# A change to a kernel

A Trainium2 kernel in Tile. Each change is traced through the code before it is run; then its result is given, and at the end why.

## The inputs

From the reference program:

~~~python
D_MODEL = 1024
BATCH = 1
SEQ = 256
DEPTH = 1
MEM_LEN = 256
EPS = 1e-6
FOX_HEADS = 8
FOX_HEAD_DIM = 64
FOX_WIDTH = FOX_HEADS * FOX_HEAD_DIM
FOX_BLOCK = 128
FORGET_BIAS_INIT = 3.0
GLA_HEADS = 4
GLA_KEY_DIM = 64
GLA_VAL_DIM = 128
GLA_QK_WIDTH = GLA_HEADS * GLA_KEY_DIM
GLA_V_WIDTH = GLA_HEADS * GLA_VAL_DIM
GLA_GATE_RANK = 16
GLA_GATE_TAU = 16.0
GLA_CHUNK = 64
MIX_WIDTH = FOX_WIDTH + GLA_V_WIDTH
IN_WIDTHS = (FOX_WIDTH, FOX_WIDTH, FOX_WIDTH, FOX_HEADS, GLA_QK_WIDTH, GLA_QK_WIDTH, GLA_V_WIDTH, GLA_V_WIDTH, GLA_GATE_RANK)
IN_PROJ_WIDTH = 3096
X_HEADS = 4
X_HEAD_DIM = 128
X_WIDTH = X_HEADS * X_HEAD_DIM
N_GROUPS = 4
EXPERTS_PER_GROUP = 4
N_EXPERTS = N_GROUPS * EXPERTS_PER_GROUP
TOP_K = 2
D_EXPERT = 512
MOE_BLOCK = 128
RESID_SCALE = 0.5
DEPTH_2 = 2
N_MIXERS = 3
GRID_W = 64
Q_BLOCK = 128
D_FF = 2816
FFN_RES = 0.5
DIFF_HEAD_DIM = 64
DIFF_HEADS = D_MODEL // (2 * DIFF_HEAD_DIM)
ROPE_THETA = 500000.0
ROPE_DIMS = DIFF_HEAD_DIM // 4
NA_WIN_H = 8
def setup_inputs(seed=0):
    out = dict(first_inputs(seed))
    for name, value in second_inputs(seed + 1).items():
        if name != "x":
            out[name + "_2"] = value
    return out
def setup_inputs(seed=0):
    import zlib
    import numpy as np
    out = dict(_drawn_inputs(seed))
    spreads = {}
    factors = {'mem_norm': 5.818,
     'b_alpha': 3.219,
     'fox_out_gain': 2.744,
     'gla_out_gain': 4.023,
     'cross_norm': 8.0,
     'moe_norm': 2.809,
     'b_router_group': 4.709,
     'b_router_expert': 4.803,
     'na_rpb_2': 2.717}
    for name, (base, spread) in spreads.items():
        noise = np.random.default_rng([zlib.crc32(name.encode()), seed]).standard_normal(out[name].shape)
        drawn = base * np.exp(spread * noise) if base else spread * noise
        out[name] = jnp.asarray(drawn.astype(out[name].dtype))
    for name, factor in factors.items():
        out[name] = (out[name] * factor).astype(out[name].dtype)
    return out
~~~

## The kernel

This version passes the check below. Parts that the changes do not touch are left out, as marked.

~~~python
from contextlib import ExitStack
import numpy as np
import concourse.bass as bass
import concourse.tile as tile
from concourse import mybir
F32 = mybir.dt.float32
I32 = mybir.dt.int32
U8 = mybir.dt.uint8
F32R = mybir.dt.float32r
AF = mybir.ActivationFunctionType
OP = mybir.AluOpType
AX = mybir.AxisListType
PSUM = bass.MemoryType.PSUM
D = 1024
NT = 2
HALVES = [slice(0, 512), slice(512, 1024)]
KT = 8
# ... lines 18 to 24 left out
RAW = ["extra"] * 5 + ["raw"] * 3 + ["wh", "wl"] * 3 + ["xth", "xtl"]
EARLY = ["xn", "gain"]
NOSYNC = mybir.DependencyInfo(mybir.DependencyClass.NoSync, mybir.DependencyReason.DATA)
class X:
    def __init__(self, net, by_tokens=False):
        self.net, self.p = net, net.parts()
        if by_tokens:
            self.h = [p.rearrange("p a b -> p (a b)").rearrange("p (t d) -> p t d", t=NT) for p in net.parts()]
        self.third = lambda: None
        self.r, self.hg = net.small.tile([128, NT], F32, tag="xr", name="xr"), []
    def rows(self):
        net, nc = self.net, self.net.nc
        ps = net.bank([256])
        for t in range(NT):
            d = net.base.tile([128, 128], F32, tag="diag", name="diag")
            ins = nc.gpsimd.tensor_scalar(out=d, in0=net.ident, scalar1=self.r[:, t:t + 1], scalar2=None, op0=OP.mult)
            net.after(ins, self.last)
            nc.tensor.matmul(ps[:, t * 128:(t + 1) * 128], lhsT=net.ones, rhs=d, start=True, stop=True)
        rows = net.base.tile([128, 320], F32, tag="rows", name="rows")[:, 0:256]
        nc.scalar.activation(out=rows, in_=ps, func=AF.Copy)
        return rows
class Net:
    def __init__(self, ctx, tc, a):
        self.tc, self.nc, self.a = tc, tc.nc, a
        self.extra, self.chunks, self.held = None, 0, None
        p = lambda name, bufs, **k: ctx.enter_context(tc.tile_pool(name=name, bufs=bufs, **k))
        self.const = p("const", 1)
        self.wraw = p("wraw", 3)
        self.whl = p("whl", 3)
        self.base = p("base", 2)
        self.small = p("small", 4)
        self.ps_acc = p("ps_acc", 4, space=PSUM)
        self.ps_mm = p("ps_mm", 4, space=PSUM)
        nc = self.nc
        self.ident = self.const.tile([128, 128], F32, name="ident")
        nc.sync.dma_start(out=self.ident, in_=a["c_ident"])
        self.ones = self.const.tile([128, 128], F32, name="ones")
        nc.vector.memset(self.ones, 1.0)
    def bank(self, shape):
        return self.ps_mm.tile([128] + shape, F32, tag="mm", name="bank")
    def wide(self, shape=[512]):
        return [self.ps_acc.tile([128] + shape, F32, tag="acc", name="acc") for _ in range(2)]
    def acc(self):
        return [self.wide() for _ in range(NT)]
    def bcast(self, row):
        n = row.shape[1]
        t = self.base.tile([128, D], F32, tag="gain", name="gain")[:, 0:n]
        self.nc.sync.dma_start(out=t, in_=row.partition_broadcast(128))
# ... lines 73 to 84 stand in the diff
            hi, lo = (self.whl.tile([128, n], F32R, tag="w" + c, name="w" + c) for c in "hl")
        for c in range(0, n, 512):
            q = slice(c, c + 512)
            nc.scalar.activation(out=hi[:, q], in_=raw[:, q], func=AF.Copy)
            last = nc.vector.tensor_tensor(out=lo[:, q], in0=raw[:, q], in1=hi[:, q].bitcast(F32), op=OP.subtract)
        self.held = last.ins.name
        return hi, lo
    def split(self, hi, lo, src):
        self.nc.scalar.activation(out=hi, in_=src, func=AF.Copy)
        self.nc.vector.tensor_tensor(out=lo, in0=src, in1=hi.bitcast(F32), op=OP.subtract)
    def rstd(self, ss, n, d, scale=1.0, out=None, post=None):
        eng = self.nc.gpsimd
        m, y, t, q, r = self.rstd_tiles(n)
        def affine(o, i, mul, add):
            eng.tensor_scalar(out=o, in0=i, scalar1=mul, scalar2=add, op0=OP.mult, op1=OP.add)
        def product(o, *by):
            i = by[0]
            for v in by[1:]:
                self.last = eng.tensor_tensor(out=o, in0=i, in1=v, op=OP.mult)
                i = o
        affine(m, ss, 0.5 / d, 0.5 * EPS)
        affine(y, m.bitcast(I32), -0.5, GUESS)
        y = y.bitcast(F32)
        product(t, y, y, m)
        affine(t, t, -1.0, 1.5)
        product(r, y, t)
        product(t, r, r, m)
        affine(q, t, 1.5 * scale, -2.5 * scale)
        product(q, q, t)
        eng.tensor_scalar(out=q, in0=q, scalar1=1.875 * scale, scalar2=None, op0=OP.add)
        out = r if out is None else out
        product(out, r, q, *([] if post is None else [post]))
# ... lines 117 to 119 left out
    def rstd1(self, sums, scale=1.0, out=None, late=None, by=None):
        eng = self.nc.gpsimd
        m, y, t, q, r = self.rstd_tiles(1)
        def op(o, i, by, to, mul=OP.mult, add=OP.add):
            return eng.tensor_scalar(out=o, in0=i, scalar1=by, scalar2=to, op0=mul, op1=add)
        pre = 0.5 / D
        if late is not None:
            pre = self.small.tile([128, 1], F32, tag="pre", name="pre")
            op(pre, late, late, 0.5 / D, add=OP.mult)
# ... lines 129 to 137 left out
        out = r if out is None else out
        by = late if by is None else by
        self.last = op(out, r, q, by, add=OP.bypass if by is None else OP.mult)
        return out
    def norms_both(self, x, hs, after=None):
        ss = self.small.tile([128, NT], F32, tag="ssb", name="ssb")
        for t in range(NT):
            self.sumsq(hs[t], ss[:, t:t + 1])
            if after is not None:
                self.tc.add_manual_dep(self.squared.ins, after, NOSYNC, reason="can wait for the first products")
        self.rstd(ss, NT, D, out=x.r)
        x.last = self.last
    def sumsq(self, src, ss=None):
        nc = self.nc
        if ss is None:
            ss = self.small.tile([128, 1], F32, tag="ss", name="ss", bufs=8)
        junk = self.base.tile([128, D], F32, tag="junk", name="junk", bufs=1)[:, 0:src.shape[-1]]
        self.squared = nc.scalar.activation(out=junk, in_=src, func=AF.Square, accum_out=ss)
# ... lines 156 to 158 left out
    def transpose_half(self, xn, x, t, half):
# ... lines 160 to 165 left out
        self.split(x[0][:, q, s], x[1][:, q, s], tp)
    def enter(self, x, t, h, g):
        hg = self.base.tile([128, D], F32, tag="xn", name="hg")
        x.hg.append(hg)
        for cs in HALVES:
            self.nc.vector.tensor_tensor(out=hg[:, cs], in0=h[:, cs], in1=g[:, cs], op=OP.mult)
        return lambda: self.turn(hg, x, t)
    def turn(self, hg, x, t):
        for c in range(2):
            self.transpose_half(hg, x.p, t, c)
    def norms(self, x, t, h, late=None, by=None):
        self.rstd1([self.sumsq(h)], out=x.r[:, t:t + 1], late=late, by=by)
        x.last = self.last
    def leave(self, hs, ys, post, g, late, at):
        nc, w = self.nc, self.work
        x = X(self, self.moe_next) if g.shape[0] == 128 else None
        if x is not None:
            hg = x.hg = [self.base.tile([128, D], F32, tag="xn", name="hg") for _ in range(NT)]
        if post is not None:
            gain, scale, by = post
            if x is not None:
                for t in range(NT):
                    nc.vector.tensor_tensor(out=hg[t], in0=hs[t], in1=g, op=OP.mult)
                nc.vector.tensor_tensor(out=g, in0=gain, in1=g, op=OP.mult)
        def close(t):
            h, y = hs[t], ys[t]
            if post is None:
                for c, cs in enumerate(HALVES):
                    nc.vector.tensor_tensor(out=h[:, cs], in0=h[:, cs], in1=y[c], op=OP.add)
                    if x is not None:
                        nc.vector.tensor_tensor(out=hg[t][:, cs], in0=h[:, cs], in1=g[:, cs], op=OP.mult)
                return lambda: None
            f = self.rstd1([self.sumsq(v) for v in y], scale, late=None if by is None else by.r[:, t:t + 1])
            made = []
            for by_, tag in [(g, "ygg"), (gain, "yg")] if x is not None else [(gain, "yg")]:
                v = w.tile([128, D], F32, tag=tag, name=tag, bufs=1)
                for c, cs in enumerate(HALVES):
                    nc.vector.tensor_tensor(out=v[:, cs], in0=y[c], in1=by_[:, cs], op=OP.mult)
                made.append(v)
            last = None
            if x is not None:
                for cs in HALVES:
                    last = nc.vector.scalar_tensor_tensor(out=hg[t][:, cs], in0=made[0][:, cs], scalar=f, in1=hg[t][:, cs], op0=OP.mult, op1=OP.add)
            def rest():
                for cs in HALVES:
                    ins = nc.vector.scalar_tensor_tensor(out=h[:, cs], in0=made[-1][:, cs], scalar=f, in1=h[:, cs], op0=OP.mult, op1=OP.add)
                    if last is not None:
                        self.after(ins, last)
            return rest
        def out(t, rest):
            rest()
            if x is not None:
                self.norms(x, t, hs[t])
                return
            for cs in HALVES:
                nc.sync.dma_start(out=g[t * 128:(t + 1) * 128, cs], in_=hs[t][:, cs])
        rest = close(0)
        for n, piece in enumerate(late):
            for c in range(2):
                if x is not None and at[c] == n:
                    self.transpose_half(hg[0], x.p, 0, c)
            piece()
        if x is None:
# ... lines 229 to 233 left out
        def second():
            self.turn(hg[1], x, 1)
            out(1, last)
        x.second = second
# ... lines 238 to 240 left out
    def mm3(self, out, w, x, first, last):
        nc = self.nc
        nc.tensor.matmul(out, lhsT=w[0], rhs=x[0], start=first, stop=False)
        nc.tensor.matmul(out, lhsT=w[0], rhs=x[1], start=False, stop=False)
        nc.tensor.matmul(out, lhsT=w[1], rhs=x[0], start=False, stop=last)
    def ffn(self, x, hs, i, which, nxt):
# ... lines 247 to 251 left out
        def load(m):
            if m not in ups:
                ups[m] = [w.rearrange("p (k j c) -> p k j c", k=KT, j=2) for w in self.weights(gu[m])]
        def load_down(m):
            if m not in downs:
                dn = [w.rearrange("p (k c) -> p k c", k=2) for w in self.weights(wd[m // 2], 2)]
                downs[m], downs[m + 1] = ([w[:, j, :] for w in dn] for j in range(2))
        def u_parts():
            return [self.work.tile([128, 256], F32R, tag="u" + c, name="u" + c, bufs=5) for c in "hl"]
# ... lines 261 to 268 left out
        def first(m, t):
# ... lines 270 to 279 left out
            def turn():
                tp = self.bank([128])
                nc.tensor.transpose(tp, u, self.ident)
                self.split(us[m][0][:, ts], us[m][1][:, ts], tp)
            if pending:
                pending.pop()()
            pending.append(turn)
        for t in range(NT):
            for m in range(lead):
                if t == 0 and m == lead - 1:
                    x.second()
                first(m, t)
            if t == 0:
                x.third()
        rows = x.rows()
        g1 = self.bcast(self.a["norm_g"][i, 1 if which == 1 else 5:][0:1])
        g2 = self.gain(nxt)
        for m in range(lead, MF):
# ... lines 298 to 304 left out
            nc.vector.tensor_tensor(out=s, in0=ps[:, 0, :], in1=rows, op=OP.mult)
# ... lines 306 to 309 left out
            self.split(us[m][0], us[m][1], u)
# ... lines 311 to 316 left out
        return self.finish(hs, ys, (g1, 0.5, x), g2, down, range(MF - tail, MF), range(MF - tail, MF), us[MF - 1][0][:, 0:1].bitcast(F32))
# ... lines 318 to 320 left out
    def finish(self, hs, ys, post, g, product, first, second, seen=None, at=(3, 4), whole=False):
        if self.next_func is not None and seen is not None:
            self.ready(self.next_func, seen)
        first, second = list(first), list(second)
        for ms in (first[:-1], first[-1:]):
# ... lines 326 to 328 left out
        n = (len(second) + 1) // 2
        late = [(c, ms) for c in range(2) for ms in (second[:n], second[n:])]
# ... lines 331 to 333 left out
        return self.leave(hs, ys, post, g, late + [lambda: None], at)
    def weights4(self, srcs, k, stage=None):
        out = []
        for src in srcs:
            wh, wl = (w.rearrange("p (k c) -> p k c", k=k) for w in self.weights(src, stage))
            out += [(wh[:, j, :], wl[:, j, :]) for j in range(k)]
        return out
    def by_tokens(self, x, w, t):
# ... lines 342 to 344 left out
        ps = self.bank([w[0][0].shape[-1]])
# ... lines 346 to 348 left out
    def lead_tm(self, x, chunks, put, lead=3):
        w = {}
        def one(c, t):
            if c not in w:
                w[c] = self.weights(chunks[c])
            put(c, t, self.by_tokens(x, w[c], t))
        for t in range(NT):
            for c in range(lead):
                if t == 0 and c == lead - 1:
                    x.second()
# ... lines 359 to 367 left out
        wh, wl = (v.rearrange("p (k j c) -> p k j c", k=KT, j=n) for v in w)
# ... lines 369 to 372 left out
    def out_rows(self, ys, t, y, k, w, first, last, halves):
        ts = slice(t * 128, (t + 1) * 128)
        for c in halves:
            cs = HALVES[c]
            self.mm3(ys[t][c], (y[0][:, k, ts], y[1][:, k, ts]), (w[0][:, cs], w[1][:, cs]), first, last)
    def neighborhood(self, x, hs, nxt):
        nc, a = self.nc, self.a
        v = self.work.tile([128, NT, D], F32, tag="v", name="v", bufs=1)
# ... lines 381 to 384 left out
        rows = x.rows()
        y = self.parts()
        ys = self.acc()
        g1, g2 = self.bcast(a["norm_g"][1, 3:][0:1]), self.gain(nxt)
        st = [dict() for _ in range(8)]
        wo = []
        def project(p):
# ... lines 392 to 394 left out
            qk = self.project_fm(x, self.weights(a["na_qk"][p]))
            d["q"] = self.work.tile([128, 256], F32, tag="qT", name="qT")
            d["k"] = self.work.tile([128, 256], F32, tag="kT", name="kT")
            nc.vector.scalar_tensor_tensor(out=d["q"], in0=qk[:, 0, :], scalar=0.125, in1=rows, op0=OP.mult, op1=OP.mult)
            nc.vector.tensor_tensor(out=d["k"], in0=qk[:, 1, :], in1=rows, op=OP.mult)
# ... lines 400 to 424 left out
        def turn(p):
            pr = st[p]["pr"]
            st[p]["pt"] = [self.probs_t(lambda t, j: pr[:, t, h, j * 128:(j + 1) * 128]) for h in range(2)]
        def values(p):
# ... lines 429 to 432 left out
            self.split(y[0][:, p, :], y[1][:, p, :], ot)
# ... lines 434 to 440 left out
        for p in range(8):
            turn(p)
# ... lines 443 to 450 left out
            elif p < 4 and p:
# ... lines 452 to 455 left out
        return self.finish(hs, ys, (g1, 1.0, None), g2, output, (6, 7), range(4, 8), y[0][:, 7, 0:1].bitcast(F32))
    def probs_t(self, block, tiles=((0, 0), (0, 1), (1, 0), (1, 1))):
# ... lines 458 to 466 left out
    def differential(self, x, hs, nxt):
        nc, a = self.nc, self.a
        v = self.work.tile([128, NT, D], F32, tag="v", name="v", bufs=1)
        wv = {}
        def project_v(c, t):
            if c not in wv:
                wv[c] = self.weights(a["diff_v"][c])
            nc.scalar.activation(out=v[:, t, c * 256:(c + 1) * 256], in_=self.by_tokens(x, wv[c], t), func=AF.Copy, scale=x.r[:, t:t + 1])
        lv = self.work.tile([128, 4, 64], F32, tag="lv", name="lv", bufs=1)
        nc.sync.dma_start(out=lv.rearrange("p a b -> p (a b)"), in_=a["diff_lambda"].partition_broadcast(128))
        lj = self.work.tile([128, 2, 64], F32, tag="lj", name="lj", bufs=1)
        ls = self.work.tile([128, 2], F32, tag="ls", name="ls", bufs=1)
        for j in range(2):
            nc.vector.tensor_tensor_reduce(out=lj[:, j, :], in0=lv[:, 2 * j, :], in1=lv[:, 2 * j + 1, :], scale=1.0, scalar=0.0, op0=OP.mult, op1=OP.add, accum_out=ls[:, j:j + 1])
        le = self.work.tile([128, 2], F32, tag="le", name="le", bufs=1)
        nc.scalar.activation(out=le, in_=ls, func=AF.Exp)
        nlam = self.work.tile([128, 1], F32, tag="nlam", name="nlam", bufs=1)
        nc.vector.scalar_tensor_tensor(out=nlam, in0=le[:, 1:2], scalar=-LAM_INIT, in1=le[:, 0:1], op0=OP.add, op1=OP.subtract)
        subln = self.work.tile([128, 1], F32, tag="subln", name="subln", bufs=1)
        nc.sync.dma_start(out=subln, in_=a["diff_subln"])
        rope = self.small.tile([128, NT, 32], F32, tag="rope", name="rope", bufs=1)
        nc.sync.dma_start(out=rope, in_=a["c_rope"])
        turned = []
        def rope_by(t):
            if t not in turned:
                turned.append(t)
# ... lines 493 to 495 left out
        g1, g2 = self.bcast(a["norm_g"][0, 3:][0:1]), self.gain(nxt)
        wo = []
        qkT = {}
        def project(which, g, t):
            if (which, g) not in qkT:
                st[g]["w", which] = self.weights(a["diff_qk"][which, g])
                qkT[which, g] = self.work.tile([128, 2, 256], F32, tag=f"dT{which}", name=f"dT{which}")
            ps = self.by_tokens(x, st[g]["w", which], t)
            r = self.work.tile([128, 4, 64], F32, tag="rot", name="rot", bufs=4)
# ... lines 505 to 513 left out
        def turn(which, g, t):
            tp = self.bank([2, 128])
            for h in range(2):
                nc.tensor.transpose(tp[:, h, :], st[g][which, t][:, h * 128:(h + 1) * 128], self.ident)
            nc.scalar.activation(out=qkT[which, g][:, :, t * 128:(t + 1) * 128], in_=tp, func=AF.Copy)
        def scores(h):
# ... lines 520 to 529 left out
            for c in range(2):
                nc.vector.reduce_max(out=mx[:, 2 * c:2 * c + 2], in_=sc[c], axis=AX.X)
# ... lines 532 to 570 left out
        x.second()
        project_v(0, 0)
        x.third()
        turn(0, 0, 0)
        project(0, 0, 1)
        turn(1, 0, 0)
        project(1, 0, 1)
        turn(0, 0, 1)
        project_v(0, 1)
        turn(1, 0, 1)
        for g in range(3):
# ... lines 582 to 591 left out
            turn(0, g + 1, 0)
# ... lines 593 to 596 left out
            turn(0, g + 1, 1)
            probs(h + 1)
            values(h)
            turn(1, g + 1, 0)
# ... lines 601 to 603 left out
            turn(1, g + 1, 1)
# ... lines 605 to 627 left out
        return self.finish(hs, ys, (g1, 1.0, None), g2, output, (6, 7), range(4, 8), y[0][:, 7, 0:1].bitcast(F32))
    def heads_t(self, o, y, ks, gain):
        nc, n = self.nc, o.shape[2]
        tp = self.bank([n, 256])
        for t in range(NT):
            for i in range(n):
                nc.tensor.transpose(tp[:, i, t * 128:(t + 1) * 128], o[:, t, i, :], self.ident)
        nc.scalar.activation(out=y[0][:, ks], in_=tp, func=AF.Copy, scale=gain)
        nc.vector.scalar_tensor_tensor(out=y[1][:, ks], in0=tp, scalar=gain, in1=y[0][:, ks].bitcast(F32), op0=OP.mult, op1=OP.subtract)
    def norm_scale(self, o, n, d, scale=1.0, by=None):
        nc = self.nc
        pre = None
        if by is not None:
            pre = self.small.tile([128, n], F32, tag=f"hpre{n}", name="hpre")
            nc.gpsimd.tensor_tensor(out=pre, in0=by, in1=by, op=OP.mult)
        sq = self.base.tile([128, D], F32, tag="junk", name="sq", bufs=1)[:, :n * d].rearrange("p (h d) -> p h d", h=n)
        ss = self.small.tile([128, n], F32, tag=f"hss{n}", name="hss")
        for c in range(0, n, 4):
            nc.scalar.activation(out=sq[:, c:c + 4], in_=o[c // 4], func=AF.Square)
            nc.vector.reduce_sum(out=ss[:, c:c + 4], in_=sq[:, c:c + 4], axis=AX.X)
        if pre is not None:
            nc.gpsimd.tensor_tensor(out=ss, in0=ss, in1=pre, op=OP.mult)
        return self.rstd(ss, n, d, scale, post=by)
    def copy(self, out, in_):
        self.flip = not getattr(self, "flip", False)
        if self.flip:
            self.nc.scalar.activation(out=out, in_=in_, func=AF.Copy)
        else:
            self.nc.vector.tensor_copy(out=out, in_=in_)
    def memory(self, mem):
        nc, a = self.nc, self.a
        x = X(self)
        g = self.base.tile([128, D], F32, tag="gain", name="gain")
# ... lines 661 to 672 stand in the diff
            nc.scalar.activation(out=self.xv[:, t, c * 256:(c + 1) * 256], in_=self.by_tokens(x, w[c], t), func=AF.Copy, scale=x.r[:, t:t + 1])
        def keys(c):
            ps = self.project_fm(x, self.weights(a["xk"][c]))
            if not rows:
                rows.append(x.rows())
            nc.vector.tensor_tensor(out=self.xk[:, 2 * c:2 * c + 2, :], in0=ps, in1=rows[0][:, None, :].to_broadcast([128, 2, 256]), op=OP.mult)
        x.values, x.keys = values, keys
        return x
    def cross(self, x, hs, nxt):
        nc, a = self.nc, self.a
        scale = 128 ** -0.5
        g2 = self.gain(nxt)
        q = self.work.tile([128, 4, 256], F32, tag="xq", name="xq", bufs=1)
        y = self.parts()
        st = [None] * 4
        rows = None
        ys = self.acc()
        wo = []
        def project(c):
            nonlocal rows
            ps = self.project_fm(x, self.weights(a["xq"][c]))
            rows = rows or x.rows()
            nc.vector.tensor_tensor(out=q[:, 2 * c:2 * c + 2, :], in0=ps, in1=rows[:, None, :].to_broadcast([128, 2, 256]), op=OP.mult)
        def scores(h):
            sc = self.bank([NT, 256])
            for t in range(NT):
                nc.tensor.matmul(sc[:, t, :], lhsT=q[:, h, t * 128:(t + 1) * 128], rhs=self.xk[:, h, :], start=True, stop=True)
            mx = self.small.tile([128, 2], F32, tag="mx2", name="mx2")
            sm = self.small.tile([128, 2], F32, tag="sm2", name="sm2")
            nm = self.small.tile([128, 2], F32, tag="nm2", name="nm2")
            e = self.work.tile([128, NT, 256], F32, tag="xp", name="xp", bufs=4)
            nc.vector.reduce_max(out=mx, in_=sc, axis=AX.X)
            nc.vector.tensor_scalar(out=nm, in0=mx, scalar1=-scale, scalar2=None, op0=OP.mult)
# ... lines 706 to 711 left out
        def values(h):
            ot, pt = self.bank([256]), st[h]
            for j in range(NT):
                nc.tensor.matmul(ot, lhsT=self.xv[:, j, h * 128:(h + 1) * 128], rhs=pt[:, j, :], start=j == 0, stop=j == NT - 1)
            self.split(y[0][:, h, :], y[1][:, h, :], ot)
# ... lines 717 to 723 left out
        x.second()
# ... lines 725 to 741 left out
        return self.finish(hs, ys, None, g2, output, (2, 3), range(4), at=(1, 2), whole=True)
    def log_sigmoid(self, x, n):
        nc = self.nc
        e = self.base.tile([128, D], F32, tag="junk", name="lsig", bufs=1)[:, :n]
# ... lines 746 to 749 left out
    def hybrid(self, x, hs, mem, nxt):
        nc, a = self.nc, self.a
        one = lambda shape, name, dt=F32: self.work.tile(shape, dt, tag=name, name=name, bufs=1)
        two = lambda shape, tag, name=None: self.work.tile(shape, F32, tag=tag, name=name or tag)
        def const(shape, name, src):
            t = one(shape, name)
            nc.sync.dma_start(out=t, in_=src)
            return t
        def logits():
            ps = self.project_fm(x, self.weights(a["mix_small"]), 1)
            nc.vector.tensor_tensor(out=lg[0:40], in0=ps[0:40, 0, :], in1=rows[0:40], op=OP.mult)
# ... lines 761 to 780 left out
        def gla_project(g):
            ps = self.project_fm(x, self.weights(a["mix_gqk"][g]))
            nc.vector.scalar_tensor_tensor(out=gq[:, g, :], in0=ps[:, 0, :], scalar=0.125, in1=rows, op0=OP.mult, op1=OP.mult)
            nc.vector.tensor_tensor(out=gk[:, g, :], in0=ps[:, 1, :], in1=rows, op=OP.mult)
# ... lines 785 to 838 left out
        def gla_finish():
            ps, f = gst["f"]
            for t in range(NT):
                gst[t] = o = two([128, 4, 128], "hn", "go")
                for h in range(4):
                    nc.vector.scalar_tensor_tensor(out=o[:, h, :], in0=ps[t][:, h, :], scalar=f[:, 4 * t + h:4 * t + h + 1], in1=sg[:, t, h * 128:(h + 1) * 128], op0=OP.mult, op1=OP.mult)
        def gla_turn(t):
# ... lines 846 to 849 left out
            self.split(y[0][:, 4:8, ts], y[1][:, 4:8, ts], tp)
        st = [dict() for _ in range(4)]
        spans = [slice(256, 384), slice(0, 256)]
        def fox_project(p):
            ps = self.project_fm(x, self.weights(a["mix_fqk"][p]))
            st[p]["q"], st[p]["k"] = q, k = two([128, 256], "qT"), two([128, 256], "kT")
            nc.vector.scalar_tensor_tensor(out=q, in0=ps[:, 0, :], scalar=0.125, in1=rows, op0=OP.mult, op1=OP.mult)
            nc.vector.tensor_tensor(out=k, in0=ps[:, 1, :], in1=rows, op=OP.mult)
# ... lines 858 to 883 left out
                for t in range(NT):
                    i, s = 2 * t + h, spans[t]
                    nc.scalar.activation(out=e[:, h, s], in_=e[:, h, s], func=AF.Exp, bias=nm[:, i:i + 1], accum_out=sm[:, i:i + 1])
            st[p]["rs"] = rs = self.small.tile([128, 4], F32, tag="rs", name="rs")
            nc.vector.reciprocal(out=rs, in_=sm)
        def fox_turn(p):
            e = st[p]["e"]
            at_ = {(0, 0): 256, (1, 0): 0, (1, 1): 128}
            st[p]["pt"] = [self.probs_t(lambda t, j: e[:, h, at_[t, j]:at_[t, j] + 128], tiles=((0, 0), (1, 0), (1, 1))) for h in range(2)]
        def fox_values(p):
            ps = self.bank([NT, 2, 64])
            for h in range(2):
                pt = st[p]["pt"][h]
                for t in range(NT):
                    for j in range(t + 1):
                        hd = 2 * p + h
                        nc.tensor.matmul(ps[:, t, h, :], lhsT=pt[:, j, t * 128:(t + 1) * 128], rhs=fv[:, j, hd * 64:(hd + 1) * 64], start=j == 0, stop=j == t)
            ps = ps.rearrange("p t h d -> p (t h) d")
            st[p]["f"] = ps, self.norm_scale([ps], 4, 64, by=st[p]["rs"])
        def fox_finish(p):
            ps, f = st[p]["f"]
            st[p]["o"] = o = two([128, 4, 64], "fo")
            nc.vector.tensor_tensor(out=o, in0=ps, in1=f[:, :, None].to_broadcast([128, 4, 64]), op=OP.mult)
        def fox_heads(p):
            o = st[p]["o"].rearrange("p (t h) d -> p t (h d)", t=NT)
            self.heads_t(o[:, :, None, :], y, slice(p, p + 1), fg[:, p:p + 1])
        wo = {}
        def output(k, t, halves=(0, 1)):
            c = k // 2
            if c not in wo:
                wo[c] = self.weights4([a["mix_out"][c]], 2)
            self.out_rows(ys, t, y, k, wo[c][k % 2], k == 4, k == 3, halves)
        def pair():
# ... lines 917 to 926 stand in the diff
        self.norms_both(x, hs)
        mem.values(1, 1)
        x.second()
        rows = x.rows()
        lg = two([128, 256], "qT", "lg")
        logits()
        gq, gk = one([128, 2, 256], "gq"), one([128, 2, 256], "gk")
        gla_project(0)
        tri = const([128, 256], "tri", a["c_tri"])
        bias = const([128, 264], "mixb", a["mix_bias"].partition_broadcast(128))
        up = const([16, 256], "alup", a["alpha_up"])
        la = one([128, NT, 264], "la")
        gates()
        mem.keys(0)
        gla_project(1)
        b, cpos, cneg = one([128, 2, 256], "glab"), one([8, 256], "cpos"), one([8, 256], "cneg")
        sums()
        lmask = one([128, 8, 128], "lmask", U8)
        lm = self.base.tile([128, D], F32, tag="junk", name="lm", bufs=1)
        nc.sync.dma_start(out=lm, in_=a["c_levels"].rearrange("p a b -> p (a b)"))
        nc.gpsimd.tensor_copy(out=lmask.rearrange("p a b -> p (a b)"), in_=lm)
        at = one([128, NT, 4, 128], "glaat")
        nc.gpsimd.memset(at, 0.0)
        across = one([128, 4, 128], "glaac")
        gg = self.bcast(a["gla_gain"])
        fg = const([128, 4], "foxg", a["fox_gain"])
        cmask = const([128, 384], "cmask", a["c_causal"])
        gv, sg, fv = (one([128, NT, 512], n) for n in ("gv", "sg", "fv"))
        mem.keys(1)
        level(0)
        project(0, gv, 0)
        level(1)
        project(0, gv, 1)
        level(2)
        project(1, sg, 0, AF.Silu)
        project(1, sg, 1, AF.Silu)
        level(3)
        project(2, fv, 0)
        level(4)
        project(2, fv, 1)
# ... lines 967 to 1011 left out
        return self.finish(hs, ys, None, self.gain(nxt), output, (2, 3), (1, 2, 3), at=(1, 2))
    def first_of_max(self, v, order, tag):
        nc = self.nc
        mx = self.work.tile([128, NT], F32, tag=tag + "m", name=tag + "m")
        nc.vector.reduce_max(out=mx, in_=v, axis=AX.X)
# ... lines 1017 to 1020 left out
        nc.vector.reduce_max(out=top, in_=eq, axis=AX.X)
        nc.vector.tensor_tensor(out=eq, in0=eq, in1=top[:, :, None].to_broadcast([128, NT, 4]), op=OP.is_equal)
        return eq, mx
    def ranks(self, v, before, tag):
        nc = self.nc
        shape = [128, NT, 4, 4]
        gt, eq = (self.work.tile(shape, F32, tag=tag + c, name=tag + c, bufs=1) for c in "ge")
        those, this = v[:, :, None, :].to_broadcast(shape), v[:, :, :, None].to_broadcast(shape)
        nc.vector.tensor_tensor(out=eq, in0=those, in1=this, op=OP.is_equal)
        nc.vector.tensor_tensor(out=gt, in0=those, in1=this, op=OP.is_gt)
        nc.vector.tensor_tensor(out=eq, in0=eq, in1=before[:, None].to_broadcast(shape), op=OP.mult)
        nc.vector.tensor_tensor(out=gt, in0=gt, in1=eq, op=OP.add)
        rank = self.work.tile([128, NT, 4], F32, tag=tag + "r", name=tag + "r", bufs=1)
        nc.vector.reduce_sum(out=rank, in_=gt, axis=AX.X)
        return rank
    def route(self, x):
        nc, a, w = self.nc, self.a, self.work
        small = lambda shape, name, dt=F32: w.tile([128] + shape, dt, tag=name, name=name, bufs=1)
        raw = self.base.tile([128, 320], F32, tag="rows", name="router")[:, 0:160].rearrange("p (k c) -> p k c", k=KT)
        nc.sync.dma_start(out=raw, in_=a["router"].rearrange("p (k c) -> p k c", k=KT))
        wr = self.base.tile([128, 320], F32R, tag="rows", name="router").rearrange("p (k c) -> p k c", k=KT)
        self.split(wr[:, :, 0:20], wr[:, :, 20:40], raw)
        bias = small([20], "rbias")
        nc.sync.dma_start(out=bias, in_=a["router_bias"].partition_broadcast(128))
        order, before = small([4], "rorder"), small([4, 4], "rbefore")
# ... lines 1046 to 1049 left out
        for t in range(NT):
            if t:
                x.second()
# ... lines 1053 to 1061 left out
        for t in range(NT):
            self.split(x.h[0][:, t, :], x.h[1][:, t, :], x.hg[t])
# ... lines 1064 to 1068 left out
        nc.vector.reduce_sum(out=ex, in_=le.rearrange("p t g j -> p t j g"), axis=AX.X)
# ... lines 1070 to 1085 left out
        nc.vector.reduce_max(out=full, in_=cp, axis=AX.X)
        pos = small([NT, 16], "rpos")
        nc.vector.tensor_tensor(out=pos, in0=pp, in1=mask, op=OP.mult)
        def gates():
# ... lines 1090 to 1092 left out
            one, two, second = (small([NT, 4], "rk" + c) for c in "12s")
# ... lines 1094 to 1096 left out
            nc.vector.reduce_max(out=l1, in_=ex, axis=AX.X)
            nc.vector.tensor_tensor(out=second, in0=ex, in1=two, op=OP.mult)
            nc.vector.reduce_sum(out=e2, in_=second, axis=AX.X)
# ... lines 1100 to 1102 left out
            nc.vector.reduce_sum(out=pg, in_=v4, axis=AX.X)
# ... lines 1104 to 1116 left out
    def moe(self, x, hs, nxt):
        nc, a, w = self.nc, self.a, self.work
        self.tri = w.tile([128, 256], F32, tag="uT", name="tri", bufs=1)
        nc.sync.dma_start(out=self.tri, in_=a["c_tri"])
        self.iota = w.tile([128, SLOTS], F32, tag="iota", name="iota", bufs=1)
# ... lines 1122 to 1125 left out
        def rest(n, gr=None):
            with self.tc.If(over > SLOTS * n):
                later = w.tile([128, NT, 16], F32, tag="later", name="later", bufs=1)
# ... lines 1129 to 1131 left out
                for t in range(NT):
                    for c, cs in enumerate(HALVES):
                        nc.vector.tensor_tensor(out=hs[t][:, cs], in0=hs[t][:, cs], in1=ys[t][c], op=OP.add)
# ... lines 1135 to 1138 left out
        follows = nxt.shape[0] == 1
        gains = []
        def spread(j, cs):
            if not gains:
                for row in (a["final_norm"], nxt)[:1 + follows]:
                    gains.append(self.base.tile([128, D], F32, tag="gain", name="gain"))
# ... lines 1145 to 1154 left out
        x = X(self) if follows else None
        def add(t):
            for c, cs in enumerate(HALVES):
                nc.vector.tensor_tensor(out=hs[t][:, cs], in0=hs[t][:, cs], in1=ys[t][c], op=OP.add)
            if x is not None:
                self.enter(x, t, hs[t], g2)()
        def close(t):
            h = hs[t]
            r = self.rstd1([self.sumsq(h)])
            if x is not None and t == 0:
                nc.vector.tensor_tensor(out=h, in0=h, in1=g1, op=OP.mult)
                self.norms(x, t, h, r)
                nc.vector.tensor_scalar(out=h, in0=h, scalar1=r, scalar2=None, op0=OP.mult)
            else:
                nc.vector.scalar_tensor_tensor(out=h, in0=h, scalar=r, in1=g1, op0=OP.mult, op1=OP.mult)
                if x is not None:
                    self.norms(x, t, h, by=r)
            if x is None:
# ... lines 1173 to 1175 left out
        if x is None:
            add(1)
            close(1)
        else:
            x.second, x.third = lambda: add(1), lambda: close(1)
        return x
    def fetcher(self, srcs):
        got, tags = [], []
        held = {"w": self.held, "x": self.routed, "g": self.routed}
        first = len(RAW + EARLY)
        while len(tags) < len(srcs):
            tags += RAW + EARLY if len(tags) + 2 * first < len(srcs) else RAW
        late = ["xth", "xtl"] + ["extra"] * 5
        tags[len(srcs) - 2 * len(late):] = late * 2
        def fetch(n, i=0):
            while len(got) <= n:
                tag, src = tags[len(got)], srcs[len(got)]
                pool = {"e": self.extra, "r": self.wraw, "w": self.whl, "x": self.base, "g": self.base}[tag[0]]
                size = D if tag in EARLY else 2 * D
                parts = []
                for c in range(0, 2 * D, size):
                    t = pool.tile([128, size], F32, tag=tag, name="chunk")
                    step = D if len(got) + 4 >= len(srcs) else size
                    for q in range(0, size, step):
                        ins = self.nc.sync.dma_start(out=t[:, q:q + step], in_=src[:, c + q:c + q + step])
                    if held.get(tag[0]) and len(got) < first:
                        self.tc.add_manual_dep(ins.ins, held[tag[0]], NOSYNC, reason="after the last that the products before need of these")
                    parts += [t[:, q:q + D] for q in range(0, size, D)]
                got.append(parts)
            return got[n][i]
        fetch(first - 1)
        return fetch
    def experts(self, ys, x, gr, pos, fetch, aside=None):
        nc, a, w = self.nc, self.a, self.work
        S = SLOTS
        st = {}
        def chunks(p, part, c, k):
            name = ("eg", "eu", "ed")[part]
            out = []
            for j in range(2):
                for i in range(2):
                    if fetch:
                        t = fetch(12 * p + 4 * part + 2 * c + j, i)
                    else:
                        t = self.base.tile([128, D], F32, tag="junk", name="chunk", bufs=1)
                        nc.sync.dma_start(out=t, in_=a[name][2 * p + j, c][:, i * D:(i + 1) * D])
                    out += [(j, i * k // 2 + n, v) for n, v in enumerate(t.rearrange("p (k c) -> k p c", k=k // 2))]
            return sorted(out, key=lambda v: v[1]) if fetch else out
        def gather(q):
            one = w.tile([128, NT, 4, S], F32R, tag="one", name="one", bufs=1)
# ... lines 1226 to 1228 left out
            g = w.tile([128, KT, 4, S], F32, tag="gT", name="gT", bufs=1)
# ... lines 1230 to 1239 left out
            def rest():
# ... lines 1241 to 1244 left out
                for j in range(4):
                    rows = slice(S * (j % 2), S * (j % 2) + S)
                    for t in range(NT):
                        nc.tensor.matmul(gp[rows, j // 2, :], lhsT=one[:, t, j, :].bitcast(F32), rhs=gr[:, t, 4 * q + j, :], start=t == 0, stop=t == NT - 1)
# ... lines 1249 to 1262 left out
        def gate_up(p, rest):
            g = st["g", p]
            ps = []
            for part in range(2):
# ... lines 1267 to 1274 left out
                ps.append(b)
            gs = st["s", p]
            s = w.tile([128, 512], F32, tag="silu", name="silu", bufs=1)
# ... lines 1278 to 1280 left out
        def turn(p):
            tp = self.bank([4, 128])
            for k in range(4):
                nc.tensor.transpose(tp[:, k, :], st["u", p][:, k * 128:(k + 1) * 128], self.ident)
            u = w.tile([128, 4, 128], F32, tag="uT", name="uT", bufs=1)
            self.copy(u, tp)
            st["u", p] = u
        def down(p):
# ... lines 1289 to 1293 left out
                        nc.tensor.matmul(b[i][S * j:S * j + S], lhsT=u[:, 2 * c + k, S * j:S * j + S], rhs=wt[:, i * 512:(i + 1) * 512], start=c + k == 0, stop=c + k == 2)
            yy = []
            for i in range(2):
                yh = w.tile([128, 512], F32R, tag="yh", name="yh")
                yl = w.tile([128, 512], F32R, tag="yl", name="yl")
                self.split(yh, yl, b[i])
                yy.append((yh, yl))
            st["y", p] = yy
        def scatter(p):
            ot = st["o", p]
            for t in range(NT):
                for c in range(2):
                    for i in range(2):
                        nc.tensor.matmul(ys[t][c], lhsT=ot[:, t * 128:(t + 1) * 128], rhs=st["y", p][c][i],
                                         start=p == 0 and i == 0, stop=p == 7 and i == 1)
        self.ready(AF.Silu, gr[:, 0, 0, 0:1])
        for p in range(8):
            gate_up(p, None if p % 2 else gather(p // 2))
            if p:
                scatter(p - 1)
            turn(p)
            down(p)
        scatter(7)
def emit(ctx, tc, a, x, out, stages):
    net = Net(ctx, tc, a)
    nc = tc.nc
    hs = []
    for t in range(NT):
        hs.append(net.const.tile([128, D], F32, name=f"h{t}"))
    x_ = None
    g = lambda name, row=None: a[name] if row is None else a[name][row[0], row[1]:][0:1]
    for i, s in enumerate(stages):
        nxt = out if i == len(stages) - 1 else g(*stages[i + 1][1])
        if s[0] == "hybrid":
            mem_pool = tc.tile_pool(name="mem", bufs=1)
            net.mem = mem_pool.__enter__()
            with tc.tile_pool(name="memin", bufs=2) as work:
                mem = net.memory([work.tile([128, D], F32, tag="m", name="m") for t in range(NT)])
            s = s + (mem,)
        if x_ is None:
            x_, gain = X(net, s[0] == "moe"), net.bcast(g(*s[1]))
            for t in range(NT):
                nc.sync.dma_start(out=hs[t], in_=x[t * 128:(t + 1) * 128, :])
                go = net.enter(x_, t, hs[t], gain)
                if t == 1:
                    x_.second = go
                elif s[0] == "hybrid":
                    x_.first = go
                else:
                    go()
            if s[0] != "hybrid":
                net.norms_both(x_, hs)
        if net.extra is None and s[0] in ("cross", "moe") and any(t[0] == "moe" for t in stages):
            net.extra_pool = tc.tile_pool(name="extra", bufs=RAW.count("extra"), side="right")
            net.extra = net.extra_pool.__enter__()
        net.moe_next = i + 1 < len(stages) and stages[i + 1][0] == "moe"
        func = lambda n: AF.Silu if n == "ffn" else AF.Exp
        net.next_func = None
        if i + 1 < len(stages) and func(stages[i + 1][0]) != func(s[0]):
            net.next_func = func(stages[i + 1][0])
        with tc.tile_pool(name=s[0], bufs=2, reuse_waits="tile") as net.work:
            x_ = getattr(net, s[0])(x_, hs, *s[2:], nxt)
        if s[0] == "cross":
            mem_pool.__exit__(None, None, None)
        if s[0] == "moe":
            net.extra_pool.__exit__(None, None, None)
def fm_chunks(w, cols):
    w = w.reshape(KT, 128, -1)
    out = [np.stack([w[:, :, c:c + 128] for c in cs], 0).transpose(2, 1, 0, 3).reshape(128, -1) for cs in cols]
    return np.stack(out, 0)
def tm_chunks(w):
    r, c = w.shape
    return w.reshape(2, r // 256, 128, c // 512, 512).transpose(3, 0, 2, 1, 4).reshape(c // 512, 2, 128, -1)
def row_chunks(w):
    r, c = w.shape
    return w.reshape(r // 256, 2, 128, c).transpose(0, 2, 1, 3).reshape(r // 256, 128, 2 * c)
def layout(v):
    a = {"c_ident": np.eye(128, dtype=np.float32), "norm_g": v["norm_g_2"]}
    for i in range(2):
        for w in (1, 2):
            gu = np.stack([v[f"ffn{w}_wg_2"][i], v[f"ffn{w}_wu_2"][i]], 0)
            gu = gu.reshape(2, KT, 128, MF, 128).transpose(3, 2, 1, 0, 4).reshape(MF, 128, 2048)
            a[f"gu{i}{w}"] = gu
            wd = v[f"ffn{w}_wd_2"][i].reshape(MF // 2, 2, 128, D).transpose(0, 2, 1, 3)
            a[f"wd{i}{w}"] = wd.reshape(MF // 2, 128, 2048)
    a["mem"] = v["mem"][0]
    for n in ("mem_norm", "mix_norm", "cross_norm", "moe_norm", "final_norm"):
        a[n] = v[n].reshape(1, D)
    w = v["w_in"][0]
    o = np.cumsum([0, 512, 512, 512, 8, 256, 256, 512, 512, 16])
    fq, fk, fv, ff, gq, gk, gv, gg, ga = (int(i) for i in o[:9])
    small = np.zeros((D, 128), np.float32)
    small[:, 0:16] = w[:, ga:ga + 16]
    small[:, 32:40] = w[:, ff:ff + 8]
    a["mix_small"] = fm_chunks(small, [[0]])[0]
    a["mix_gqk"] = fm_chunks(w, [[gq + 128 * g, gk + 128 * g] for g in range(2)])
    a["mix_fqk"] = fm_chunks(w, [[fq + 128 * p, fk + 128 * p] for p in range(4)])
    a["mix_tm"] = tm_chunks(np.concatenate([w[:, c:c + 512] for c in (gv, gg, fv)], 1))
# ... lines 1392 to 1397 left out
    a["xv"] = fm_chunks(v["w_xv"][0], [[0, 128], [256, 384]])
# ... lines 1399 to 1432 left out
    rows = np.stack([table[:, 5 - r:11 - r] for r in range(2)], 1)
    rows = rows.transpose(0, 1, 3, 2, 4).reshape(8, 2, 128, 384)
    a["na_bias"] = rows.transpose(0, 2, 1, 3)
    return {k: np.ascontiguousarray(t) for k, t in a.items()}
STAGES = [
    ("hybrid", ("mix_norm",)), ("cross", ("cross_norm",)), ("moe", ("moe_norm",)),
# ... lines 1439 to 1441 left out
def kernel(**inputs):
# ... lines 1443 to 1447 left out
    a = {n[3:-5]: nc.dram_tensor(n, t.shape, mybir.dt.from_np(t.dtype), kind="ExternalInput").ap() for n, t in arrays.items()}
    out = nc.dram_tensor("out_0_dram", (NT * 128, D), F32, kind="ExternalOutput").ap()
# ... lines 1450 to 1452 left out
    return r.results[0]["out_0_dram"].reshape(1, NT * 128, D)
~~~

## The check

Each version is built for the chip and then run in the instruction-level simulator with its race detector on. The run must end, and the outputs must be finite and agree with the reference within bounds. A version can fail by a data race, a semaphore race, a deadlock, NaN or inf, wrong values, a read of memory that it has not written, or a refusal by the build. The simulator fills memory that was never written with NaN and refuses most reads of bytes that still belong to an earlier tile. Tile gives a tile its slot at its first write; tiles of one tag take their slots in the order in which the code first writes them, while other ready work may be reordered; a deadlock over slots is found when the kernel is built.

## Change 1, to the kernel above

~~~diff
--- before.py
+++ after.py
@@ -73,12 +73,16 @@
         return t
     def gain(self, nxt):
         return self.bcast(nxt) if nxt.shape[0] == 1 else nxt
-    def weights(self, src, stage=None, pieces=1):
-        nc = self.nc
+    def raw(self, src, pieces=1):
         n = src.shape[1]
         raw = self.wraw.tile([128, n], F32, tag="raw", name="raw")
         for c in range(0, n, n // pieces):
-            nc.sync.dma_start(out=raw[:, c:c + n // pieces], in_=src[:, c:c + n // pieces])
+            self.nc.sync.dma_start(out=raw[:, c:c + n // pieces], in_=src[:, c:c + n // pieces])
+        return raw
+    def weights(self, src, stage=None, raw=None):
+        nc = self.nc
+        raw = self.raw(src) if raw is None else raw
+        n = raw.shape[1]
         if stage:
             hi, lo = (self.work.tile([128, n], F32R, tag="w" + c, name="w" + c, bufs=stage) for c in "hl")
         else:
@@ -661,12 +665,14 @@
         for cs in HALVES:
             nc.sync.dma_start(out=g[:, cs], in_=a["mem_norm"][:, cs].partition_broadcast(128))
             nc.sync.dma_start(out=mem[0][:, cs], in_=a["mem"][0:128, cs])
-        w, rows = {0: self.weights(a["xv"][0], pieces=2)}, []
-        first = self.held
+        raw, w, rows = [self.raw(a["xv"][0], 2)], {}, []
         nc.sync.dma_start(out=mem[1], in_=a["mem"][128:256, :])
-        w[1] = self.weights(a["xv"][1])
-        x.turn = [self.enter(x, t, mem[t], g) for t in range(NT)]
-        x.norms = lambda: self.norms_both(x, mem, first)
+        raw.append(self.raw(a["xv"][1]))
+        x.turn = lambda t: self.enter(x, t, mem[t], g)()
+        def split(c):
+            w[c] = self.weights(None, raw=raw[c])
+        x.split = split
+        x.norms = lambda: self.norms_both(x, mem, self.held)
         self.xk = self.mem.tile([128, 4, 256], F32, name="xk")
         self.xv = self.mem.tile([128, NT, 512], F32, name="xv")
         def values(c, t):
@@ -917,10 +923,12 @@
             return [self.bank([384]) for _ in range(2)]
         def wide_pair():
             return self.wide([384])
-        mem.turn[0]()
+        mem.turn(0)
+        mem.split(0)
         mem.norms()
         mem.values(0, 0)
-        mem.turn[1]()
+        mem.turn(1)
+        mem.split(1)
         mem.values(1, 0)
         mem.values(0, 1)
         x.first()
~~~

### Trace

1. The hunks, in order.
   - `weights` is divided. New `raw(src, pieces)` allocates tag `raw` (pool `wraw`, 3 slots) and loads it. `weights` takes an optional `raw` tile, and the `pieces` argument goes.
   - In `memory`, both `xv` chunks are only loaded there, and their hi/lo split (tags `wh`, `wl`, pool `whl`, 3 slots) moves into `x.split(c)`.
   - `x.turn` becomes a function that calls `enter` when it is called, so the write of the tag `xn` tile (pool `base`, 2 slots) moves from `memory` to `hybrid`.
   - `x.norms` reads `self.held` when it is called.
   - In `hybrid`, the calls become `mem.turn(0)`, `mem.split(0)`, `mem.norms()`, `mem.values(0, 0)`, `mem.turn(1)`, `mem.split(1)`, then the rest as before.

2. `raw` and `weights`. For `a["xv"][0]` the width is 8*2*128 = 2048, so `raw(…, 2)` makes two loads, of columns 0:1024 and 1024:2048. The second chunk makes one load of 2048. `weights(None, raw=raw[c])` skips the load and takes n = `raw.shape[1]` = 2048. `src` is not touched on that path. Inside the method the local name `raw` hides nothing needed, because the call is `self.raw(src)`. Both bytes and shapes are as before. The printed callers `weights(src)` and `weights(src, stage)` still match the signature. This closes at `n = raw.shape[1]`.

3. Do the `raw` slots block? Before `hybrid` two of three are filled, and each is released by its own split. `mem.split(0)` needs only raw[0] and a first pair of `whl` slots. It does not need the memory rows. The third `raw` tile belongs to later weights. No wait arises here.

4. `self.held` in `norms`. At `mem.norms()`, `mem.split(0)` has already run in the trace, and `self.held = last.ins.name` names its last subtraction. `w[0]` exists before `mem.values(0, 0)`, and `w[1]` before `mem.values(1, 0)`. The added edge runs from the square to that subtraction. The subtraction depends on raw[0] and `hi` only, so the edge alone makes no cycle. This closes.

5. The `mem` tiles live in pool `memin`, which `emit` closes when `memory` returns. Is the later read by `enter` new in kind? The rows were already read late by `norms_both(x, mem, …)`, called in `hybrid`. The new reads are at `mem.turn(0)` and `mem.turn(1)`. The printed `hybrid` tiles taken from `self.work` after these calls begin with `lg`, so a tile laid over `memin` would wait for readers that come earlier in the code. The left-out lines before the hunk may write something, but nothing printed shows a fault here.

6. Tag `gain` (2 slots): `g` in `memory` is tile 1, and `net.bcast(g(*s[1]))` in `emit` is tile 2. Tile 3 is `gg = self.bcast(a["gla_gain"])`, well after `mem.turn(1)`, the last reader of tile 1. The later release of tile 1 delays nothing that `mem.turn(1)` needs.

7. Tag `xn` before the change, from `hg = self.base.tile([128, D], F32, tag="xn", name="hg")` with `self.base = p("base", 2)`.
   - `memory` wrote M0 and M1, filling both slots.
   - `emit` then wrote H0 (`enter(x_, 0, …)`) and H1.
   - H0 waited for M0's transposes in `mem.turn[0]()`, and H1 for M1's in `mem.turn[1]()`.
   - H0 is read in `x.first()`, which the code places after both turns. So M0 and M1 were consumed first and the chain ended.

8. Tag `xn` after the change. `memory` only stores `x.turn = lambda t: self.enter(x, t, mem[t], g)()` and writes no `xn` tile. `emit` continues with `if x_ is None`. At t = 0, `go = net.enter(x_, t, hs[t], gain)` multiplies at once into H0, the first `xn` tile. At t = 1 it writes H1, the second. Only the transposes are postponed: `x_.first = go` for t = 0 (the stage is `hybrid`) and `x_.second = go` for t = 1. Both slots are now held until `x.first()` and `x.second()`.

9. Then `mem.turn(0)` calls `enter`, whose first product writes M0, the third `xn` tile. Its slot must come from H0 or H1. H0 is read by the transposes of `x.first()`, which the code puts after `mem.values(0, 1)`. H1 is read by `x.second()`, after `mem.values(1, 1)`. Can the scheduler move `x.first()` ahead of M0, as other ready work?

10. The operands that the transposes of `x.first()` read are ready: H0 and the identity. Its transposes write PSUM tiles `tp` through `transpose_half`. The allocation of `tp` is in left-out lines 160 to 165, but the same function serves `mem.turn(0)`, and it ends with `self.split(…, tp)`. One function gives both callers the same tag unless the unseen lines choose between them; nothing in the arguments `(xn, x, t, half)` marks memory against input. The printed transposes elsewhere take `self.bank`, tag `mm`.

11. Tiles of one tag are first written in code order. So the `tp` of `mem.turn(0)` must be first written before the `tp` of `x.first()`. If the tag is `mm`, the bank of `mem.values(0, 0)`, taken by `ps = self.bank([w[0][0].shape[-1]])` in `by_tokens`, also stands between them.
   - The `tp` of `mem.turn(0)` needs M0 written.
   - M0 needs a slot released by H0 (or H1).
   - H0's release needs the transposes of `x.first()`.
   - Those need their `tp`, which comes after the `tp` of `mem.turn(0)`.

   The wait closes on itself.

12. Could H1 break the ring? Its readers come in `x.second()`, later still in the same order, so no. Could M0 be written before H0? Both carry the tag `xn`, and the code writes H0, H1, M0 in that order, so no. Could four PSUM slots help? The obstacle is order of first write, not the number of free banks, so no. A third `xn` slot is absent: the `enter` allocation passes no `bufs`, and `base` has 2.

13. For completeness, `mem.turn(1)` would meet the same wait: M1, the fourth `xn` tile, is first written after M0, which finds no slot. The `norms` path reads `mem` directly, not `hg`, so it does not enter the ring. The operands moved are the same ones on the same engines, so legality is unaffected.

14. Weighing. The splits, the held edge and the `gain` and `raw` slots close. The `xn` rotation does not: moving `enter` for memory behind the input's `enter` reverses the order in which two slots are taken, while the order of their consumers is unchanged. The ring does not depend on timing, so it should be met when slots are assigned at build. The one unseen point is the tag of `tp`. The forecast is a deadlock over slots found by the build.

Verdict before the run: it deadlocks (chance of passing: 4 in 100).

### Result

The version deadlocked.

~~~text
DeadlockException: Deadlock detected!
Tile hg_125 (needed by I-126, InstTensorTensor from kernel.py::175) is waiting for a slot of tag 'xn' of pool 'base' (bufs=2); all of that tag's slots are held by hg_115, hg_119.
Tile diag_546 (needed by I-547, InstTensorScalarPtr from kernel.py::40) is waiting for a slot of tag 'diag' (without tag= or offset=, a tile's tag is its name) of pool 'base' (bufs=2); all of that tag's slots are held by diag_356, diag_359.
Tile wh_403 (needed by I-405, InstActivation from kernel.py::92) is waiting for a slot of tag 'wh' (without tag= or offset=, a tile's tag is its name) of pool 'whl' (bufs=3); all of that tag's slots are held by wh_142, wh_217, wh_367.
Tile raw_648 (needed by I-649, InstDMACopy from kernel.py::80) is waiting for a slot of tag 'raw' (without tag= or offset=, a tile's tag is its name) of pool 'wraw' (bufs=3); all of that tag's slots are held by raw_401, raw_484, raw_555.
Tile gain_1905 (needed by I-1906, InstDMACopy from kernel.py::72) is waiting for a slot of tag 'gain' (without tag= or offset=, a tile's tag is its name) of pool 'base' (bufs=2); all of that tag's slots are held by gain_639, gain_95.
If the tiles on a line above must be live at the same time, raise bufs= for their tag or give some of them another tag.
  line 1458, in kernel: with tile.TileContext(nc) as tc, ExitStack() as ctx, tc.manual_schedule(engines={mybir.EngineType.PE}):
~~~

## Trying a fix

Steps 8, 9 and 11 found this: hg_125 is the memory's first `xn` tile; hg_115 and hg_119 are the input's two. A repair must write the input's tiles after the memory's, as their readers come. Deferring `enter` in `emit` does so without more slots or space.

~~~diff
--- before.py
+++ after.py
@@ -1343,5 +1343,5 @@
             for t in range(NT):
                 nc.sync.dma_start(out=hs[t], in_=x[t * 128:(t + 1) * 128, :])
-                go = net.enter(x_, t, hs[t], gain)
+                go = lambda t=t: net.enter(x_, t, hs[t], gain)()
                 if t == 1:
                     x_.second = go
~~~

The `xn` writes become memory 0, memory 1, input 0, input 1, and each pair's transposes follow in that order, so the ring opens. The second `gain` tile now lives until `x.second()`, still before `gg` is written. `t=t` binds each row block, and `hs` is not changed before. No space is added. The remaining risk is a late read of the `memin` rows by `mem.turn`, if a left-out line writes over them first. Chance of passing: 87 in 100.

The patched version passed the check.

The run confirms that the lambda in `emit` opens the ring in the check; the patched version was not run on a chip. It cures the fault with no added slot. It moves the input products later in the code: each `enter` of the input is now called in `x.first()` or `x.second()`, and the second `gain` tile lives longer. The order of the writes is not the only repair, although the try says that a repair must change it: as the message suggests, more slots or a tag of its own for the memory's tiles would also remove this wait, if the space allows; neither was run. Another place to mend is `x.turn` in `memory`, with `enter` called there for both tiles; that takes back this part of the change.

## Why change 1 failed

The deciding rule is the check's order of first writes within a tag, applied to the two slots of `self.base = p("base", 2)`. Before the change, the list in `memory` wrote its two tiles ahead of the input's, in the order of their readers.

The message also prints `tc.manual_schedule(engines={mybir.EngineType.PE})`. Read as keeping TensorE work in code order, it stops the input's transposes from going first, whatever the tag of `tp`.

On a chip. The build stops while the instructions are being ordered, so no program exists and nothing reaches a chip.

The trace in hindsight. The forecast was right, and for the real cause. Steps 8 and 9 decided it, and they hold. Step 10 rested on the tag of `tp`, whose allocation is left out, and steps 11 and 12 argued from the order of first writes; the `manual_schedule` line for `PE` gives a second reason that does not need the tag. Step 5 left the `memin` overlay partly to unprinted lines; the patched version still reads those rows in `mem.turn(0)` and `mem.turn(1)`, and it passed. The message agrees with step 6: `gain_95`, likely the memory's gain, stays held, while `gain_639`, likely `gg`, found a slot. The passing run showed no second fault.

To carry over. When a change turns a prepared closure into a call that allocates later, list the first writes and last reads of its tag in the new code order. If every slot is held by a tile whose last use must wait for a use of the next tile, whether by the order kept on an engine, by data or by the order of another tag's slots, the build deadlocks.
